# A change to a kernel

A Trainium2 kernel in Tile. Each change is traced through the code before it is run; then its result is given, and at the end why.

## The inputs

From the reference program:

~~~python
D_MODEL = 1024
BATCH = 1
SEQ = 1024
DEPTH = 1
PLE_DIM = 256
NORM_EPS = 1e-6
S5_WIDTH = 512
S5_GROUP = 16
S5_GROUPS = S5_WIDTH // S5_GROUP
S5_STATE = 64
S5_DT_MIN = 1e-3
S5_DT_MAX = 1e-1
LRU_WIDTH = 1280
LRU_HEADS = 10
LRU_HEAD_DIM = LRU_WIDTH // LRU_HEADS
LRU_C = 8.0
CONV_WIDTH = 4
IN_SPLITS = (
    S5_WIDTH,
    2 * S5_WIDTH,
    2 * S5_WIDTH + LRU_WIDTH,
    2 * S5_WIDTH + 2 * LRU_WIDTH,
    2 * S5_WIDTH + 2 * LRU_WIDTH + D_MODEL,
)
IN_COLS = 2 * S5_WIDTH + 2 * LRU_WIDTH + 2 * D_MODEL
kernel_name = 'hybrid_s5_rglru_gated_parallel'
~~~

The reference program's inputs, by name, type and shape:

~~~text
x: float32 [1, 1024, 1024]
p: float32 [1, 1, 1024, 256]
g_pre: float32 [1, 1024]
w_in: float32 [1, 1024, 5632]
s5_a_re: float32 [1, 32, 64]
s5_a_im: float32 [1, 32, 64]
s5_log_dt: float32 [1, 32]
s5_b_re: float32 [1, 32, 64, 16]
s5_b_im: float32 [1, 32, 64, 16]
s5_c_re: float32 [1, 32, 16, 64]
s5_c_im: float32 [1, 32, 16, 64]
s5_d: float32 [1, 512]
w_glu: float32 [1, 512, 1024]
w_bs: float32 [1, 512, 1024]
conv_w: float32 [1, 4, 1280]
conv_b: float32 [1, 1280]
lru_w_a: float32 [1, 10, 128, 128]
lru_b_a: float32 [1, 1280]
lru_w_x: float32 [1, 10, 128, 128]
lru_b_x: float32 [1, 1280]
lru_lambda: float32 [1, 1280]
w_bl: float32 [1, 1280, 1024]
w_out: float32 [1, 1024, 1024]
g_post: float32 [1, 1024]
w_ple: float32 [1, 256, 1024]
w_ple_gate: float32 [1, 1024, 1024]
~~~

## The kernel

This version passes the check below. Parts that the changes do not touch are left out, as marked.

~~~python
import math
from contextlib import ExitStack
import concourse.bass as bass
import concourse.tile as tile
from concourse import mybir
from concourse._compat import with_exitstack
from concourse.masks import make_identity
F32 = mybir.dt.float32
F32R = mybir.dt.float32r
I32 = mybir.dt.int32
AF = mybir.ActivationFunctionType
ALU = mybir.AluOpType
PSUM = bass.MemoryType.PSUM
DRAM = bass.MemoryType.DRAM
P = 128
NT = 1024
HT = 512
ND = 8
NS = 4
NL = 10
EPS = 1e-6
MAGIC = 12582912.0
# ... lines 23 to 25 left out
TWO_PI = (6.28125, 0.0019340515136718750, 1.2552365660667419e-06, -4.6957524e-10)
CPAR = (("g_pre", 8), ("g_post", 8), ("lam", 10), ("b_a", 10), ("b_x", 10), ("conv_b", 10), ("conv_w", 40))
SPAR = (("a_re", 16), ("a_im", 16), ("log_dt", 16), ("d_skip", 32),
        ("b_re", 256), ("b_im", 256), ("c_re", 256), ("c_im", 256))
PARTS = ("A11", "S2", "A12", "S3", "S1", "A22", "S4")
PARTS_EARLY_12 = ("A11", "S2", "A12", "S1", "S3", "S4", "A22")
def weight_plan():
# ... lines 33 to 37 left out
    def cut(c):
        for o in range(0, c[1], 4):
            quads.append(("plain", c, o, min(4, c[1] - o)))
    def col(name, m, ks):
        return [(name, k, m) for k in ks]
    def plain(names):
        for o in range(0, len(names), 8):
            cut(chunk(names[o:o + 8]))
    def pairs(name, rows, nk, gates=None, parts=PARTS):
        h = nk // 2
        lo, hi = range(h), range(h, nk)
        c0 = chunk([b for ks in (lo, hi) for r in rows for b in col(name, r[0], ks)])
        c1 = chunk([b for ks in (lo, hi) for r in rows for b in col(name, r[1], ks)])
        for n, part in enumerate(parts):
            quads.append((part, c0, c1, 4))
            if n == 0 and gates is not None:
# ... lines 54 to 61 stand in the diff
        pairs("w_in", [(8 + m, 18 + m)], ND, m - 1 if m else None, PARTS_EARLY_12)
    pairs("w_in", [(6, 7)], ND, NL - 1)
    for d in range(ND):
        if d == 3:
            for js in ((0, 2), (1, 3)):
                pairs("w_glu", [(4 + j, j) for j in js], NS)
        if d == 0:
            for ks in (range(0, 4), range(4, 8), range(8, 10)):
                plain(col("w_bl", 0, ks) + col("w_bl", 1, ks))
        elif d > 1:
            for ks in (range(0, 8), range(8, 10)):
                plain(col("w_bl", d, ks))
    for d in range(0, ND, 4):
        pairs("w_bs", [(d, d + 1), (d + 2, d + 3)], NS)
    lo, hi = range(4), range(4, 8)
    for cs in ([chunk(col("w_out", m, ks) + col("w_out", m + 1, ks))
                for g in (0, 4) for ks in (lo, hi) for m in (g, g + 2)],
               [chunk(col("w_ple_gate", m, range(ND))) for m in range(ND)]):
        for _ in range(2):
            for c in cs:
# ... lines 82 to 84 left out
class Weights:
    RING = 6
    RAW = 4
    def __init__(self, ctx, tc, src):
        self.nc = tc.nc
        self.src = src
        self.rawp = ctx.enter_context(tc.tile_pool(name="wraw", bufs=self.RAW))
        self.tmp = ctx.enter_context(tc.tile_pool(name="wtmp", bufs=1))
        self.ring = ctx.enter_context(tc.tile_pool(name="wring", bufs=self.RING))
        self.raws = {}
        self.live = [[], []]
# ... lines 96 to 100 left out
        self.pos = 0
    def load(self, c):
        if c[1] == 2:
            t = self.tmp.tile([P, 2 * P], F32, tag="rawg", name=f"wraw{self.loads}")
        else:
            t = self.rawp.tile([P, 8 * P], F32, tag="raw", name=f"wraw{self.loads}")
# ... lines 107 to 109 left out
    def fetch(self, upto):
        while self.fetched <= min(upto, len(QUADS) - 1):
            q = QUADS[self.fetched]
            need = 2 if q[0] == "A11" else 1 if q[0] == "plain" and q[2] == 0 else 0
            small = need == 1 and q[1][1] == 2
            live = self.live[small] = [i for i in self.live[small] if i >= len(self.done)]
            if need + len(live) > (1 if small else self.RAW):
                return
            if need:
                last = self.fetched + (6 if need == 2 else 1 if q[1][1] > 4 else 0)
                last += need == 2 and self.fetched + 1 < len(QUADS) and QUADS[self.fetched + 1][0] == "plain"
                live += [last] * need
                self.raws[self.fetched] = [self.load(c) for c in q[1:1 + need]]
            elif q[0] == "plain":
                self.raws[self.fetched] = self.raws[self.fetched - 1]
            self.fetched += 1
    def sum(self, upto):
        G = self.nc.gpsimd
        while len(self.ready) <= min(upto, len(QUADS) - 1):
            i = len(self.ready)
            self.fetch(i)
            q = QUADS[i]
            s = self.sums
            def add(name, a, b, op, into=None):
                if into is None:
                    s[name] = self.tmp.tile([P, HT], F32, tag=name, name=f"w{name}_{i}")
                else:
                    s[name] = s[into]
                G.tensor_tensor(s[name], s[a], s[b], op)
            if q[0] == "plain":
                _, c, o, n = q
                self.ready.append((self.raws[i][0][:, o * P:(o + n) * P], n))
                continue
            if q[0] == "A11":
                r0, r1 = self.raws[i]
                s.update(A11=r0[:, :HT], A12=r0[:, HT:], A21=r1[:, :HT], A22=r1[:, HT:])
            elif q[0] == "S2":
                add("S1", "A21", "A22", ALU.add)
                add("S2", "S1", "A11", ALU.subtract)
            elif q[0] == "S3":
                add("S3", "A11", "A21", ALU.subtract, "A21")
            elif q[0] == "S4":
                add("S4", "A12", "S2", ALU.subtract, "S2")
            self.ready.append((s[q[0]], 4))
    def make(self, upto):
        nc = self.nc
        while len(self.done) <= min(upto, len(QUADS) - 1):
            i = len(self.done)
            self.sum(i)
            src, n = self.ready[i]
            t = self.ring.tile([P, 2, 4, P], F32R, tag="q", name=f"wq{i}")
            hi = t[:, 0].rearrange("p b m -> p (b m)")[:, :n * P]
            lo = t[:, 1].rearrange("p b m -> p (b m)")[:, :n * P]
            nc.scalar.activation(hi, src, AF.Copy)
            nc.gpsimd.tensor_tensor(lo, src, hi.bitcast(F32), ALU.subtract)
            self.done.append(t)
    def next(self):
        self.make(self.pos)
        t = self.done[self.pos]
# ... lines 169 to 176 stand in the diff
@with_exitstack
def tile_hybrid_trunk(
    ctx: ExitStack,
    tc: tile.TileContext,
    x: bass.AP,
    p: bass.AP,
    w: bass.AP,
    cpar: bass.AP,
    spar: bass.AP,
    out: bass.AP,
):
    nc = tc.nc
    V, S, G, T = nc.vector, nc.scalar, nc.gpsimd, nc.tensor
    const = ctx.enter_context(tc.tile_pool(name="const", bufs=1))
    dram = ctx.enter_context(tc.tile_pool(name="dram", bufs=1, space=DRAM))
    pp = ctx.enter_context(tc.tile_pool(name="pp", bufs=6, space=PSUM))
    px = ctx.enter_context(tc.tile_pool(name="px", bufs=2, space=PSUM))
    W = Weights(ctx, tc, w)
    pages = ctx.enter_context(tc.tile_pool(name="pages", bufs=1))
    page_pool = {i: pages for i in range(14)}
    def page(i, name, dt=F32R):
        return page_pool[i].tile([P, 2 * NT], dt, tag=f"pg{i}", name=name)
    ple_d = dram.tile([ND, P, NT], F32, name="ple_d")
    sgl_d = dram.tile([ND, P, NT], F32, name="sgl_d")
    sgs_d = dram.tile([ND, P, NT], F32, name="sgs_d")
    sil_d = dram.tile([NS, P, NT], F32, name="sil_d")
    ms_d = dram.tile([ND, P, NT], F32, name="ms_d")
    yl_d = dram.tile([NL, P, NT], F32, name="yl_d")
    u_d = dram.tile([NS, 8, 16, 8, P], F32, name="u_d")
    y_d = dram.tile([NS, 8, 16, 8, P], F32, name="y_d")
# ... lines 207 to 212 left out
    ident = cst([P, P], "ident")
    make_identity(nc, ident)
    halfpi = cst([P, 1], "halfpi", math.pi / 2)
    cp_t = cst([P, sum(n for _, n in CPAR)], "cp_t")
    sp8 = cst([P, NL], "sp8")
    nsp8 = cst([P, NL], "nsp8")
    cp = {}
    o = 0
    for nm, n in CPAR:
        cp[nm] = cp_t[:, o:o + n]
        o += n
    gpre, gpost, conv_w, conv_b, b_a, b_x = (
        cp[n] for n in ("g_pre", "g_post", "conv_w", "conv_b", "b_a", "b_x"))
    HALF = [slice(0, HT), slice(HT, NT)]
    def split(hi, lo, src, eng=None):
        S.activation(hi, src, AF.Copy)
        (eng or V).tensor_tensor(lo, src, hi.bitcast(F32), ALU.subtract)
    def three(ps, wb, xb, start, stop, more=False):
        (wh, wl), (xh, xl) = wb, xb
        T.matmul(ps, wh, xh, start=start, stop=False, skip_group_check=more)
        T.matmul(ps, wh, xl, start=False, stop=False, skip_group_check=more)
        T.matmul(ps, wl, xh, start=False, stop=stop, skip_group_check=more)
    def bank(name):
        return pp.tile([P, HT], F32, tag="pp", name=name)
    bg = []
    def tick():
        for g in list(bg):
            if next(g, bg) is bg:
                bg.remove(g)
    def drain():
        while bg:
            tick()
    def plain(nk, rhs, name, halves=(0, 1), wblocks=None):
        ps = {h: bank(f"ps_{name}_{h}") for h in halves}
        k = 0
        while k < nk:
            if wblocks is None:
                W.ahead()
            for wb in (wblocks or W.next()):
                for h in halves:
                    three(ps[h], wb, rhs(k, h), k == 0, k == nk - 1)
                k += 1
# ... lines 255 to 270 stand in the diff
                tick()
        return ps
    def strassen(ops, kh, npr, pool, name, dest, done, early_12=False, post=lambda: None):
        rng = range(npr)
        def run(op, banks, start):
            W.ahead()
            q = W.next()
            for i in rng:
                for k in range(kh):
                    three(banks[i], q[i * kh + k], ops[op](k), start and k == 0, k == kh - 1, not start)
            tick()
        def banks(n):
            return [bank(f"{name}{n}{i}") for i in rng]
        xs = banks("X")
        run("B11", xs, True)
        u2 = pool if isinstance(pool, list) else [
            pool.tile([P, HT], F32, tag=f"u2{i}", name=f"{name}u2{i}", bufs=2 if npr == 1 else 1) for i in rng]
        for i in rng:
            S.activation(u2[i], xs[i], AF.Copy)
        post()
        ys = banks("Y")
        run("T2", ys, True)
# ... lines 293 to 295 left out
        run("B21", xs, False)
        for i in rng:
            done(i, "11", xs[i])
        post()
        mid = [("T3", banks("Z"), "21", "T4"), ("T1", banks("W"), "12", "B22")]
# ... lines 301 to 303 left out
        for n, (op, bs, _, _) in enumerate(mid):
# ... lines 305 to 310 left out
        for n, (_, bs, which, op) in enumerate(mid):
# ... lines 312 to 318 left out
    def build_ops(q, ops, lo_eng):
        q11, q12, q21, q22 = q
        split(*ops["B11"], q11, lo_eng())
        split(*ops["B22"], q22, lo_eng())
        yield
        V.tensor_tensor(q11, q12, q11, ALU.subtract)
        V.tensor_tensor(q12, q22, q12, ALU.subtract)
        V.tensor_tensor(q22, q22, q11, ALU.subtract)
        split(*ops["T2"], q22, lo_eng())
        yield
        split(*ops["B21"], q21, lo_eng())
        V.tensor_tensor(q21, q21, q22, ALU.subtract)
        split(*ops["T3"], q12, lo_eng())
        yield
        split(*ops["T1"], q11, lo_eng())
        split(*ops["T4"], q21, lo_eng())
        yield
    def tok_rstd(pool, ssq, n, name, res, diag=None):
        nch = n // P
        ps = px.tile([P, HT], F32, tag="px", name=f"pst_{name}")
        for c in range(nch):
            T.matmul(ps[:, c:c + 1], ssq[:, c * P:(c + 1) * P], ones[:, 0:1], start=True, stop=True)
        yield
        v = pool.tile([P, 4, ND], F32, tag="rs", name=f"rs_{name}")
        var, r, t, sd = (v[:, i, :nch] for i in range(4))
        V.tensor_scalar(var, ps[:, :nch], 1.0 / (ND * P), EPS, ALU.mult, ALU.add)
        S.activation(sd, var, AF.Sqrt)
        V.reciprocal(r, sd)
        V.tensor_tensor(t, r, r, ALU.mult)
        V.tensor_tensor(t, t, var, ALU.mult)
        V.tensor_scalar(t, t, -0.5, 1.5, ALU.mult, ALU.add)
        V.tensor_tensor(r, r, t, ALU.mult)
        if diag is None:
            diag = pool.tile([P, nch * P], F32, tag="diag", name=f"diag_{name}")
        diag = diag.rearrange("p (c t) -> p c t", c=nch)
        for h in range(n // HT):
# ... lines 355 to 368 stand in the diff
        V.tensor_scalar(kf, x0, LOG2E, MAGIC, ALU.mult, ALU.add)
        V.tensor_scalar(kf, kf, MAGIC, None, ALU.subtract)
        V.scalar_tensor_tensor(x0, kf, -LN2_HI, x0, ALU.mult, ALU.add)
# ... lines 372 to 380 stand in the diff
        V.tensor_scalar(q, sc, 0.5, None, ALU.subtract)
        V.tensor_tensor(m1, m1, q, ALU.add)
        V.tensor_scalar(m1, m1, 2.0, None, ALU.mult)
        return e, m1
    def quarter(t):
        return t.rearrange("p (k n) -> p k n", n=HT)
    tc.swap_default_side()
    s5x = ExitStack()
    sk = s5x.enter_context(tc.tile_pool(name="sk", bufs=1))
# ... lines 390 to 419 stand in the diff
    r8 = sk.tile([P, 16], F32, name="r8")
    sinp = sk.tile([P, 128], F32, name="sinp")
# ... lines 422 to 593 stand in the diff
    wk = s5x.enter_context(tc.tile_pool(name="wk", bufs=1))
    c_re, c_im, c_nim = (g16(cc[:, i]) for i in range(3))
    cosv = cosp.rearrange("p (m i) -> p m i", m=8)
    sinv = sinp.rearrange("p (m i) -> p m i", m=8)
    s5 = {}
    def s5_table(hb):
        i0 = 2 * hb
        tt = wk.tile([P, 2, 2, P], F32, tag="tt", name=f"tt{hb}", bufs=2)
        s5["tt", hb] = tt
        sa = wk.tile([P, 2, 2, 64], F32, tag="sa", name=f"sa{hb}")
        sb = wk.tile([P, 2, 2, 64], F32, tag="sb", name=f"sb{hb}")
        V.memset(tt[:, 0, :, 0:1], 1.0)
        V.memset(tt[:, 1, :, 0:1], 0.0)
        for m in range(7):
            n = 1 << m
            er = cosv[:, m + 1, i0:i0 + 2].unsqueeze(1).unsqueeze(3).to_broadcast([P, 2, 2, n])
            ei = sinv[:, m + 1, i0:i0 + 2].unsqueeze(1).unsqueeze(3).to_broadcast([P, 2, 2, n])
            src = tt[:, :, :, 0:n]
            V.tensor_tensor(sa[:, :, :, :n], src, er, ALU.mult)
            V.tensor_tensor(sb[:, :, :, :n], src, ei, ALU.mult)
            V.tensor_tensor(tt[:, 0, :, n:2 * n], sa[:, 0, :, :n], sb[:, 1, :, :n], ALU.subtract)
            V.tensor_tensor(tt[:, 1, :, n:2 * n], sa[:, 1, :, :n], sb[:, 0, :, :n], ALU.add)
            if m >= 3:
                yield
    def powers(t, hb, sl):
        return t[:, sl, 2 * hb:2 * hb + 2].rearrange("p d i -> p i d").unsqueeze(3)
    def s5_out_weights(hb):
        i0 = 2 * hb
        ca_r, ca_i = (wk.tile([P, 2, 9, 16], F32, tag=f"ca_{n}", name=f"ca_{n}{hb}", bufs=2) for n in "ri")
        s5["ca", hb] = (ca_r, ca_i)
        t9 = wk.tile([P, 4, P], F32, tag="kt", name=f"t9_{hb}").rearrange("p g m -> p (g m)")[:, :288]
        t9 = t9.rearrange("p (i d c) -> p i d c", i=2, d=9)
        pr, pi = (powers(t, hb, slice(0, 9)).to_broadcast([P, 2, 9, 16]) for t in (pw_r, pw_i))
        cr, ci, cn = (t[:, i0:i0 + 2, :].unsqueeze(2).to_broadcast([P, 2, 9, 16]) for t in (c_re, c_im, c_nim))
        G.tensor_tensor(ca_r, pr, cr, ALU.mult)
        G.tensor_tensor(t9, pi, ci, ALU.mult)
        G.tensor_tensor(ca_r, ca_r, t9, ALU.subtract)
        G.tensor_tensor(ca_i, pr, cn, ALU.mult)
        G.tensor_tensor(t9, pi, cr, ALU.mult)
        G.tensor_tensor(ca_i, ca_i, t9, ALU.subtract)
    def s5_main(hb, table):
        b, i0, g0 = hb // 2, 2 * hb, 4 * (hb % 2)
# ... lines 636 to 645 left out
        br, bi = (t[:, i0:i0 + 2, :].unsqueeze(2).to_broadcast([P, 2, 8, 16]) for t in (bb_r, bb_i))
# ... lines 647 to 656 left out
        ps = px.tile([P, HT], F32, tag="px", name=f"pwin{hb}")
# ... lines 658 to 665 left out
        for g2 in range(2):
            ps = px.tile([P, HT], F32, tag="px", name=f"pkt{hb}_{g2}")
# ... lines 668 to 685 left out
        yield
        q = wk.tile([P, 2, 2, P], F32, tag="q", name=f"q{hb}")
        cosb = tt[:, 0].unsqueeze(1).to_broadcast([P, 2, 2, P])
        sinb = tt[:, 1].unsqueeze(1).to_broadcast([P, 2, 2, P])
# ... lines 690 to 692 left out
        V.tensor_tensor(q[:, 1], ta[:, 1], tb[:, 0], ALU.subtract)
        if hb < 7:
            s5_out_weights(hb + 1)
        yield
        qf = q.rearrange("p r i k -> p (r i k)")
        V.tensor_tensor_scan(qf, dec.rearrange("p r i k -> p (r i k)"), qf, 0.0, ALU.mult, ALU.add)
        next(table, None)
# ... lines 700 to 703 left out
        V.tensor_tensor(q[:, 0, :, 1:], ta[:, 0, :, :e], tb[:, 1, :, :e], ALU.subtract)
        V.tensor_tensor(q[:, 1, :, 1:], ta[:, 1, :, :e], tb[:, 0, :, :e], ALU.add)
        yield
        next(table, None)
        ysb = wk.tile([P, 4, P], F32, tag="kt", name=f"ysb{hb}")
        for g2 in range(2):
            ps = px.tile([P, HT], F32, tag="px", name=f"py{hb}_{g2}")
            rows = slice(64 * g2, 64 * g2 + 64)
            for i in range(2):
                gl = 2 * i + g2
                o_ = ps[:, i * P:(i + 1) * P]
                T.matmul(o_, toep[:, gl, :], U[:, gl, :], start=True, stop=False)
                for r, ct_ in enumerate((ca_r, ca_i)):
                    T.matmul(o_, ct_[rows, i, 1:9, :].rearrange("p d c -> p (d c)"), q[rows, r, i, :],
                             start=False, stop=r == 1)
            S.activation(ysb[:, g2::2, :], ps[:, :2 * P].rearrange("p (g k) -> p g k", g=2), AF.Gelu_apprx_tanh)
        for j in range(8):
            nc.sync.dma_start(y_d[b][g0:g0 + 4, :, j, :].rearrange("g c k -> c g k"), ysb[16 * j:16 * j + 16])
# ... lines 722 to 735 stand in the diff
        def dest(i, which):
            return tmp(f"c{which}_{wm}")
        def done(i, which, c):
            row, h = m + int(which[0]) - 1, int(which[1]) - 1
            t = c
            if which == "11" or silu:
                t = tmp(f"sg{which}_{wm}")
            S.activation(t, c, AF.Sigmoid)
            if silu:
                V.tensor_tensor(t, t, c, ALU.mult)
            nc.sync.dma_start(dst[row][:, HALF[h]], t)
        strassen(hop, 4, 1, pool, f"L{wm}", dest, done)
    bg.append(s5_all())
    for m in range(0, ND, 2):
        light(36 + m, m, sgl_d, False, ev, ev_tile)
    for m in range(0, ND, 2):
        light(28 + m, m, sgs_d, False, ev, ev_tile)
    light(4, 0, sil_d, True, ev, ev_tile)
    drain()
    s5x.close()
    lctx = ExitStack()
    l1 = lctx.enter_context(tc.tile_pool(name="l1", bufs=1))
    def lru_pair(m):
        xp = l1.tile([P, NT + 3], F32, tag="xp", name=f"xp{m}")
        c = l1.tile([P, NT], F32, tag="c", name=f"c{m}", bufs=2)
        g = l1.tile([P, NT], F32, tag="g", name=f"g{m}", bufs=2)
        V.memset(xp[:, 0:3], 0.0)
        w_ = [conv_w[:, 4 * m + j:4 * m + j + 1] for j in range(4)]
        def taps(h, js):
            cs = c[:, HALF[h]]
            for j in js:
                xs = xp[:, h * HT + j:h * HT + j + HT]
                if j == 3:
                    V.tensor_scalar(cs, xs, w_[3], conv_b[:, m:m + 1], ALU.mult, ALU.add)
# ... lines 770 to 782 left out
    def lru_rest(m, taps, c, g):
# ... lines 784 to 793 left out
        wb = W.next()
        def gates(h):
            for t, b, bias in ((r, wb[0], b_a), (i, wb[1], b_x)):
                ps = px.tile([P, HT], F32, tag="px", name=f"pg{m}{h}")
# ... lines 798 to 803 left out
        sq = l1.tile([P, NT], F32, tag="sq", name=f"sq{m}")
# ... lines 805 to 807 left out
        S.activation(ta, r, AF.Tanh, scale=sp8[:, m:m + 1])
# ... lines 809 to 811 left out
        S.activation(r, r, AF.Exp, scale=nsp8[:, m:m + 1])
# ... lines 813 to 819 left out
        for _ in range(3 if m < NL - 1 else 1):
# ... lines 821 to 847 left out
        (G if m in (2,) else V).tensor_tensor(yl[m][:, 1], t[:, 1], t[:, 0], ALU.subtract)
# ... lines 849 to 871 left out
        for _ in gen:
# ... lines 873 to 891 left out
    def bl(ds):
# ... lines 893 to 897 left out
        ps = two(NL, ylr, "bl") if len(ds) > 1 else [plain(NL, ylr, f"bl{ds[0]}")]
# ... lines 899 to 905 left out
    drain()
# ... lines 907 to 939 left out
    drain()
# ... lines 941 to 948 left out
    slot = [0, 0]
    todo, late, mls = [], [], []
    def prefetch():
        while len(mls) < min(len(todo), 3):
            _, _, row, h = todo[len(mls)]
# ... lines 954 to 958 left out
        for _ in range(min(n, len(todo))):
# ... lines 960 to 993 left out
    def load_x():
        for i in (11, 12, 13, 14):
            x1p.append(page(i, f"x1{i}", F32).rearrange("p (k n) -> p k n", k=2))
        for k in range(ND):
            nc.sync.dma_start(x1p[k // 2][:, k % 2], x[k * P:(k + 1) * P, :])
# ... lines 999 to 1001 left out
    def out_half(h):
        mix = [quarter(page(15 + 2 * h + q, f"mix{h}{q}", F32)) for q in range(2)]
        ssq = sqp[:, h, :]
        bs = {}
        for n in range(2 * ND):
# ... lines 1007 to 1016 left out
            ps = bs[m]
# ... lines 1018 to 1020 left out
            else:
                sq = sqp[:, 2 + m % 2, :]
# ... lines 1023 to 1026 left out
    def post_half(h, mix, ssq):
        out_ = []
        yield from tok_rstd(po, ssq, HT, f"post{h}", out_)
        rb = out_[0]
# ... lines 1031 to 1037 left out
    def gate_half(h, hl):
        for m in range(ND):
            pl = plp[:, m % 4, :]
            nc.sync.dma_start(pl, ple_d[m][:, HALF[h]])
            ps = plain(ND, lambda k, _: (hl(0, k), hl(1, k)), f"pg{h}{m}", (h,))[h]
            sb = sbp[:, m % 4, :]
# ... lines 1044 to 1048 left out
    drain()
# ... lines 1050 to 1053 left out
    drain()
    bg.append(post_half(1, *m1))
    gate_half(0, x1hl[0])
    drain()
    gate_half(1, x1hl[1])
def kernel(**inputs):
# ... lines 1060 to 1066 left out
    for nm, k, m in BLOCKS:
        if nm in ("w_a", "w_x"):
# ... lines 1069 to 1075 left out
    v = {
# ... lines 1077 to 1086 left out
        "d_skip": np.tile(a["s5_d"][0].reshape(32, 16).T, (8, 1)),
# ... lines 1088 to 1101 left out
    aps = [
        nc.dram_tensor(n, t.shape, mybir.dt.from_np(t.dtype), kind="ExternalInput").ap()
        for n, t in arrays.items()
    ]
    aps.append(nc.dram_tensor("out_t", (NT, NT), F32, kind="ExternalOutput").ap())
# ... lines 1107 to 1110 left out
~~~

## The check

Each version is built for the chip and then run in the instruction-level simulator with its race detector on. The run must end, and the outputs must be finite and agree with the reference within bounds. A version can fail by a data race, a semaphore race, a deadlock, NaN or inf, wrong values, a read of memory that it has not written, or a refusal by the build. The simulator fills memory that was never written with NaN and refuses most reads of bytes that still belong to an earlier tile. Tile gives a tile its slot at its first write; tiles of one tag take their slots in the order in which the code first writes them, while other ready work may be reordered; a deadlock over slots is found when the kernel is built.

## Change 1, to the kernel above

~~~diff
--- before.py
+++ after.py
@@ -54,8 +54,9 @@
                 plain([("w_a", gates, 0), ("w_x", gates, 0)])
     for m in range(0, ND, 2):
         plain(col("w_ple", m, range(2)) + col("w_ple", m + 1, range(2)))
-    for m in range(NS):
-        plain(col("w_in", m, range(ND)))
+    for m in range(0, NS, 2):
+        for ks in (range(4), range(4, ND)):
+            plain(col("w_in", m, ks) + col("w_in", m + 1, ks))
     for m in (36, 38, 40, 42, 28, 30, 32, 34, 4):
         pairs("w_in", [(m, m + 1)], ND)
     for m in range(NL):
@@ -169,8 +170,8 @@
         n = QUADS[self.pos][3]
         self.pos += 1
         return [(t[:, 0, b, :], t[:, 1, b, :]) for b in range(n)]
-    def ahead(self):
-        n = self.pos + self.RING - 2
+    def ahead(self, held=1):
+        n = self.pos + self.RING - 1 - held
         self.make(n)
         self.fetch(n + 8)
         self.sum(n + 2)
@@ -255,16 +256,17 @@
             if wblocks is None:
                 tick()
         return ps
-    def two(nk, rhs, name):
+    def two(nk, rhs, name, pre=lambda k: None):
         ps = [[bank(f"ps_{name}{t}_{h}") for h in range(2)] for t in range(2)]
         for k0 in range(0, nk, 4):
-            W.ahead()
             wb = W.next()
             if k0 + 4 <= nk:
-                W.ahead()
                 wb += W.next()
             n = len(wb) // 2
             for k in range(k0, k0 + n):
+                pre(k)
+                if k % 2 == 0:
+                    W.ahead(2)
                 for t in range(2):
                     for h in range(2):
                         three(ps[t][h], wb[t * n + k - k0], rhs(k, h), k == 0, k == nk - 1)
@@ -355,14 +357,14 @@
             pb = px.tile([P, HT], F32, tag="px", name=f"psb_{name}_{h}")
             for c in range(4):
                 cc = 4 * h + c
-                V.tensor_scalar(diag[:, cc, :], ident, r[:, cc:cc + 1], None, ALU.mult)
+                (G if h else V).tensor_scalar(diag[:, cc, :], ident, r[:, cc:cc + 1], None, ALU.mult)
             yield
             for c in range(4):
                 cc = 4 * h + c
                 T.matmul(pb[:, c * P:(c + 1) * P], ones, diag[:, cc, :], start=True, stop=True)
             res.append(pb)
         yield
-    def pexp(take, src, n, name):
+    def pexp(take, src, n):
         x0, kf, q, e, m1 = (take(n) for _ in range(5))
         si = take(n).bitcast(I32)
         V.tensor_scalar(x0, src, -87.3, 89.0, ALU.max, ALU.min)
@@ -372,9 +374,11 @@
         V.scalar_tensor_tensor(x0, kf, -LN2_LO, x0, ALU.mult, ALU.add)
         V.tensor_scalar(si, kf, 126.0, 8388608.0, ALU.add, ALU.mult)
         sc = si.bitcast(F32)
+        yield
         V.tensor_scalar(q, x0, 1.0 / math.factorial(9), None, ALU.mult)
         for d in range(8, 0, -1):
             V.scalar_tensor_tensor(q, q, 1.0 / math.factorial(d), x0, ALU.add, ALU.mult)
+        yield
         V.scalar_tensor_tensor(e, q, 1.0, sc, ALU.add, ALU.mult)
         V.tensor_scalar(e, e, 2.0, None, ALU.mult)
         V.tensor_tensor(m1, q, sc, ALU.mult)
@@ -390,30 +394,18 @@
     pctx = ExitStack()
     pro = pctx.enter_context(tc.tile_pool(name="pro", bufs=1))
     xt = pro.tile([P, ND, NT], F32, name="xt")
-    sdp = page(9, "sdp", F32)
-    ssq = sdp[:, :NT]
-    pf = page(2, "pf", F32).rearrange("p (k n) -> p k n", k=2)
-    p_hi = page(3, "p_hi").rearrange("p (k n) -> p k n", k=2)
-    p_lo = page(6, "p_lo").rearrange("p (k n) -> p k n", k=2)
-    sqs = page(7, "sqs", F32).rearrange("p (k n) -> p k n", k=2)
-    nc.sync.dma_start(pf[:, 0, :], p[0:P, :])
-    nc.sync.dma_start(pf[:, 1, :], p[P:2 * P, :])
-    W.make(0)
-    nc.sync.dma_start(cp_t, cpar)
-    for k in range(2):
-        nc.sync.dma_start(xt[:, k, :], x[k * P:(k + 1) * P, :])
-    W.make(2)
-    for k in range(2, ND):
-        nc.sync.dma_start(xt[:, k, :], x[k * P:(k + 1) * P, :])
-    for k in range(2):
-        split(p_hi[:, k, :], p_lo[:, k, :], pf[:, k, :])
-    S.activation(ssq, xt[:, 0, :], AF.Square)
-    for k in range(1, ND):
-        sq = sqs[:, k % 2, :]
-        S.activation(sq, xt[:, k, :], AF.Square)
-        V.tensor_tensor(ssq, ssq, sq, ALU.add)
-    for k in range(ND):
-        V.tensor_scalar(xt[:, k, :], xt[:, k, :], gpre[:, k:k + 1], None, ALU.mult)
+    def two_rows(i, name, dt=F32):
+        return page(i, name, dt).rearrange("p (k n) -> p k n", k=2)
+    sdp = two_rows(9, "sdp")
+    ssq = sdp[:, 0]
+    pf, p_hi, p_lo = two_rows(12, "pf"), two_rows(3, "p_hi", F32R), two_rows(6, "p_lo", F32R)
+    sqs = two_rows(7, "sqs")
+    ple_sb = [two_rows(i, f"ple_sb{i}") for i in (4, 5, 13, 8)]
+    scratch = page(2, "scratch", F32)
+    NPAR = sum(n for _, n in SPAR)
+    pt = scratch[:, :NPAR - 512]
+    ET = mybir.EngineType
+    ctx.enter_context(tc.manual_schedule(engines={ET.PE, ET.DVE, ET.Activation, ET.Pool}))
     cc = sk.tile([P, 3, 256], F32, name="cc")
     bb = sk.tile([P, 2, 256], F32, name="bb")
     dd = sk.tile([16, 32, 16], F32, name="dd")
@@ -422,172 +414,242 @@
     cosp = sk.tile([P, 128], F32, name="cosp")
     pw = sk.tile([P, 2, 9, 16], F32, name="pw")
     toep = sk.tile([P, 4, P], F32, name="toep")
+    tq64 = sk.tile([P, 84], F32, name="tq64")
     G.memset(toep, 0.0)
-    sps = [page(4 + j, f"sp{j}", F32) for j in range(2)]
-    spo = [0, 0]
-    def take(n):
-        j = 0 if spo[0] + n <= 2 * NT else 1
-        spo[j] += n
-        assert spo[j] <= 2 * NT
-        return sps[j][:, spo[j] - n:spo[j]]
-    pt = take(sum(n for _, n in SPAR))
-    nc.sync.dma_start(pt, spar)
-    pv = {}
-    o = 0
-    for nm, n in SPAR:
-        pv[nm] = pt[:, o:o + n]
-        o += n
-    def small(n, name):
-        return take(n)
-    ex_in = small(26, "ex_in")
-    V.tensor_copy(ex_in[:, 0:16], pv["log_dt"])
-    V.scalar_tensor_tensor(ex_in[:, 16:26], cp["lam"], -1.0, cp["lam"], ALU.mult, ALU.min)
-    ex1, _ = pexp(take, ex_in, 26, "a")
-    dt = ex1[:, 0:16]
-    el = ex1[:, 16:26]
-    z, z2, lg = small(10, "z"), small(10, "z2"), small(10, "lg")
-    V.tensor_scalar(z, el, 2.0, None, ALU.add)
-    V.reciprocal(z, z)
-    V.tensor_tensor(z, z, el, ALU.mult)
-    V.tensor_tensor(z2, z, z, ALU.mult)
-    V.tensor_scalar(lg, z2, 1.0 / 19.0, None, ALU.mult)
-    for n in (17, 15, 13, 11, 9, 7, 5, 3):
-        V.scalar_tensor_tensor(lg, lg, 1.0 / n, z2, ALU.add, ALU.mult)
-    V.scalar_tensor_tensor(lg, lg, 1.0, z, ALU.add, ALU.mult)
-    V.tensor_scalar(z2, cp["lam"], -1.0, 0.0, ALU.mult, ALU.max)
-    V.scalar_tensor_tensor(lg, lg, 2.0, z2, ALU.mult, ALU.add)
-    V.tensor_scalar(sp8, lg, 8.0, None, ALU.mult)
-    V.tensor_scalar(nsp8, lg, -8.0, None, ALU.mult)
-    mg_in = small(32, "mg_in")
-    V.tensor_tensor(mg_in[:, 0:16], pv["a_re"], dt, ALU.mult)
-    V.tensor_scalar(mg_in[:, 16:32], mg_in[:, 0:16], 8.0, None, ALU.mult)
-    ex2, em2 = pexp(take, mg_in, 32, "b")
-    mag, em1 = ex2[:, 0:16], em2[:, 0:16]
-    V.tensor_copy(r8, ex2[:, 16:32])
-    ph = small(128, "ph")
-    V.tensor_tensor(ph[:, 0:16], pv["a_im"], dt, ALU.mult)
-    for m in range(7):
-        V.tensor_scalar(ph[:, 16 * (m + 1):16 * (m + 2)], ph[:, 0:16], 8.0 * 2 ** m, None, ALU.mult)
-    kq, sn, cs, cosm = (small(128, n) for n in ("kq", "sn", "cs", "cosm"))
-    V.tensor_scalar(kq, ph, 1.0 / (2.0 * math.pi), MAGIC, ALU.mult, ALU.add)
-    V.tensor_scalar(kq, kq, MAGIC, None, ALU.subtract)
-    for c in TWO_PI:
-        V.scalar_tensor_tensor(ph, kq, -c, ph, ALU.mult, ALU.add)
-    V.tensor_scalar(ph, ph, 3.1415925, -3.1415925, ALU.min, ALU.max)
-    S.activation(sn, ph, AF.Sin, scale=0.5)
-    S.activation(cs, ph, AF.Sin, scale=-0.5, bias=halfpi)
-    V.scalar_tensor_tensor(sinp, sn, 2.0, cs, ALU.mult, ALU.mult)
-    V.scalar_tensor_tensor(cosm, sn, -2.0, sn, ALU.mult, ALU.mult)
-    V.tensor_scalar(cosp, cosm, 1.0, None, ALU.add)
-    pw_r, pw_i = pw[:, 0], pw[:, 1]
-    tq = take(64).rearrange("p (d i) -> p d i", d=4)
-    V.memset(pw_r[:, 0, :], 1.0)
-    V.memset(pw_i[:, 0, :], 0.0)
-    V.tensor_tensor(pw_r[:, 1, :], mag, cosp[:, 0:16], ALU.mult)
-    V.tensor_tensor(pw_i[:, 1, :], mag, sinp[:, 0:16], ALU.mult)
-    for n in (1, 2, 4):
-        br = pw_r[:, n:n + 1, :].to_broadcast([P, n, 16])
-        bi = pw_i[:, n:n + 1, :].to_broadcast([P, n, 16])
-        ar, ai = pw_r[:, 1:1 + n, :], pw_i[:, 1:1 + n, :]
-        dr, di = pw_r[:, 1 + n:1 + 2 * n, :], pw_i[:, 1 + n:1 + 2 * n, :]
-        t = tq[:, :n, :]
-        V.tensor_tensor(t, ai, bi, ALU.mult)
-        V.tensor_tensor(dr, ar, br, ALU.mult)
-        V.tensor_tensor(dr, dr, t, ALU.subtract)
-        V.tensor_tensor(t, ai, br, ALU.mult)
-        V.tensor_tensor(di, ar, bi, ALU.mult)
-        V.tensor_tensor(di, di, t, ALU.add)
-    nr, den, zr, zi, tz = (small(16, n) for n in ("nr", "den", "zr", "zi", "tz"))
-    lr, li = pv["a_re"], pv["a_im"]
-    ni = pw_i[:, 1, :]
-    V.tensor_tensor(nr, mag, cosm[:, 0:16], ALU.mult)
-    V.tensor_tensor(nr, nr, em1, ALU.add)
-    V.tensor_tensor(den, lr, lr, ALU.mult)
-    V.tensor_tensor(tz, li, li, ALU.mult)
-    V.tensor_tensor(den, den, tz, ALU.add)
-    V.reciprocal(den, den)
-    V.tensor_tensor(zr, nr, lr, ALU.mult)
-    V.tensor_tensor(tz, ni, li, ALU.mult)
-    V.tensor_tensor(zr, zr, tz, ALU.add)
-    V.tensor_tensor(zr, zr, den, ALU.mult)
-    V.tensor_tensor(zi, ni, lr, ALU.mult)
-    V.tensor_tensor(tz, nr, li, ALU.mult)
-    V.tensor_tensor(zi, zi, tz, ALU.subtract)
-    V.tensor_tensor(zi, zi, den, ALU.mult)
+    def load_x(ks):
+        for k in ks:
+            nc.sync.dma_start(xt[:, k, :], x[k * P:(k + 1) * P, :])
+    W.fetch(0)
+    for k in range(2):
+        for h in range(2):
+            nc.sync.dma_start(pf[:, k, HALF[h]], p[k * P:(k + 1) * P, HALF[h]])
+    nc.sync.dma_start(cp_t, cpar)
+    nc.sync.dma_start(pt, spar[:, :NPAR - 512])
+    W.fetch(1)
+    load_x(range(0, 3))
+    W.fetch(2)
+    load_x(range(3, 6))
+    W.fetch(3)
+    load_x(range(6, 8))
+    W.fetch(7)
+    nc.sync.dma_start(cc[:, :2], spar[:, NPAR - 512:].rearrange("p (r n) -> p r n", r=2))
+    W.make(0)
+    for k in range(2):
+        for h in range(2):
+            split(p_hi[:, k, HALF[h]], p_lo[:, k, HALF[h]], pf[:, k, HALF[h]])
+    W.make(1)
     def g16(t):
         return t.rearrange("p (i c) -> p i c", i=16)
-    bt = g16(take(256))
-    zrb = zr.unsqueeze(2).to_broadcast([P, 16, 16])
-    zib = zi.unsqueeze(2).to_broadcast([P, 16, 16])
+    pw_r, pw_i = pw[:, 0], pw[:, 1]
     bb_r, bb_i = g16(bb[:, 0]), g16(bb[:, 1])
-    V.tensor_tensor(bb_r, g16(pv["b_re"]), zrb, ALU.mult)
-    V.tensor_tensor(bt, g16(pv["b_im"]), zib, ALU.mult)
-    V.tensor_tensor(bb_r, bb_r, bt, ALU.subtract)
-    V.tensor_tensor(bb_i, g16(pv["b_im"]), zrb, ALU.mult)
-    V.tensor_tensor(bt, g16(pv["b_re"]), zib, ALU.mult)
-    V.tensor_tensor(bb_i, bb_i, bt, ALU.add)
-    V.tensor_copy(cc[:, 0], pv["c_re"])
-    V.tensor_copy(cc[:, 1], pv["c_im"])
-    V.tensor_scalar(cc[:, 2], pv["c_im"], -1.0, None, ALU.mult)
-    V.tensor_tensor(
-        dd, ident[:16, :16].unsqueeze(1).to_broadcast([16, 32, 16]),
-        pv["d_skip"][:16].unsqueeze(2).to_broadcast([16, 32, 16]), ALU.mult)
-    ple_sb = page(8, "ple_sb", F32).rearrange("p (k n) -> p k n", n=HT)
-    n = 0
-    for m in range(0, ND, 2):
-        wb = W.next()
-        W.ahead()
-        for q in range(2):
-            ps = plain(2, lambda k, h: (p_hi[:, k, HALF[h]], p_lo[:, k, HALF[h]]), f"ple{m + q}",
-                       wblocks=wb[2 * q:2 * q + 2])
+    def s5_params():
+        used = [NPAR - 512]
+        def take(n):
+            used[0] += n
+            assert used[0] <= 2 * NT
+            return scratch[:, used[0] - n:used[0]]
+        pv = {}
+        o = 0
+        for nm, n in SPAR[:-2]:
+            pv[nm] = pt[:, o:o + n]
+            o += n
+        ex_in = take(26)
+        V.tensor_copy(ex_in[:, 0:16], pv["log_dt"])
+        V.scalar_tensor_tensor(ex_in[:, 16:26], cp["lam"], -1.0, cp["lam"], ALU.mult, ALU.min)
+        ex1, _ = yield from pexp(take, ex_in, 26)
+        dt = ex1[:, 0:16]
+        el = ex1[:, 16:26]
+        yield
+        z, z2, lg = take(10), take(10), take(10)
+        V.tensor_scalar(z, el, 2.0, None, ALU.add)
+        V.reciprocal(z, z)
+        V.tensor_tensor(z, z, el, ALU.mult)
+        V.tensor_tensor(z2, z, z, ALU.mult)
+        V.tensor_scalar(lg, z2, 1.0 / 19.0, None, ALU.mult)
+        for n in (17, 15, 13, 11, 9, 7, 5, 3):
+            V.scalar_tensor_tensor(lg, lg, 1.0 / n, z2, ALU.add, ALU.mult)
+        yield
+        V.scalar_tensor_tensor(lg, lg, 1.0, z, ALU.add, ALU.mult)
+        V.tensor_scalar(z2, cp["lam"], -1.0, 0.0, ALU.mult, ALU.max)
+        V.scalar_tensor_tensor(lg, lg, 2.0, z2, ALU.mult, ALU.add)
+        V.tensor_scalar(sp8, lg, 8.0, None, ALU.mult)
+        V.tensor_scalar(nsp8, lg, -8.0, None, ALU.mult)
+        yield
+        mg_in = take(32)
+        V.tensor_tensor(mg_in[:, 0:16], pv["a_re"], dt, ALU.mult)
+        V.tensor_scalar(mg_in[:, 16:32], mg_in[:, 0:16], 8.0, None, ALU.mult)
+        ex2, em2 = yield from pexp(take, mg_in, 32)
+        mag, em1 = ex2[:, 0:16], em2[:, 0:16]
+        V.tensor_copy(r8, ex2[:, 16:32])
+        yield
+        ph = take(128)
+        V.tensor_tensor(ph[:, 0:16], pv["a_im"], dt, ALU.mult)
+        for m in range(7):
+            V.tensor_scalar(ph[:, 16 * (m + 1):16 * (m + 2)], ph[:, 0:16], 8.0 * 2 ** m, None, ALU.mult)
+        yield
+        kq, sn, cs, cosm = (take(128) for _ in range(4))
+        V.tensor_scalar(kq, ph, 1.0 / (2.0 * math.pi), MAGIC, ALU.mult, ALU.add)
+        V.tensor_scalar(kq, kq, MAGIC, None, ALU.subtract)
+        for c in TWO_PI:
+            V.scalar_tensor_tensor(ph, kq, -c, ph, ALU.mult, ALU.add)
+        V.tensor_scalar(ph, ph, 3.1415925, -3.1415925, ALU.min, ALU.max)
+        S.activation(sn, ph, AF.Sin, scale=0.5)
+        S.activation(cs, ph, AF.Sin, scale=-0.5, bias=halfpi)
+        yield
+        V.scalar_tensor_tensor(sinp, sn, 2.0, cs, ALU.mult, ALU.mult)
+        V.scalar_tensor_tensor(cosm, sn, -2.0, sn, ALU.mult, ALU.mult)
+        V.tensor_scalar(cosp, cosm, 1.0, None, ALU.add)
+        yield
+        tq = tq64[:, :64].rearrange("p (d i) -> p d i", d=4)
+        V.memset(pw_r[:, 0, :], 1.0)
+        V.memset(pw_i[:, 0, :], 0.0)
+        V.tensor_tensor(pw_r[:, 1, :], mag, cosp[:, 0:16], ALU.mult)
+        V.tensor_tensor(pw_i[:, 1, :], mag, sinp[:, 0:16], ALU.mult)
+        for n in (1, 2, 4):
+            yield
+            br = pw_r[:, n:n + 1, :].to_broadcast([P, n, 16])
+            bi = pw_i[:, n:n + 1, :].to_broadcast([P, n, 16])
+            ar, ai = pw_r[:, 1:1 + n, :], pw_i[:, 1:1 + n, :]
+            dr, di = pw_r[:, 1 + n:1 + 2 * n, :], pw_i[:, 1 + n:1 + 2 * n, :]
+            t = tq[:, :n, :]
+            V.tensor_tensor(t, ai, bi, ALU.mult)
+            V.tensor_tensor(dr, ar, br, ALU.mult)
+            V.tensor_tensor(dr, dr, t, ALU.subtract)
+            V.tensor_tensor(t, ai, br, ALU.mult)
+            V.tensor_tensor(di, ar, bi, ALU.mult)
+            V.tensor_tensor(di, di, t, ALU.add)
+        yield
+        nr, den, zr, zi, tz = (take(16) for _ in range(5))
+        lr, li = pv["a_re"], pv["a_im"]
+        ni = pw_i[:, 1, :]
+        V.tensor_tensor(nr, mag, cosm[:, 0:16], ALU.mult)
+        V.tensor_tensor(nr, nr, em1, ALU.add)
+        V.tensor_tensor(den, lr, lr, ALU.mult)
+        V.tensor_tensor(tz, li, li, ALU.mult)
+        V.tensor_tensor(den, den, tz, ALU.add)
+        V.reciprocal(den, den)
+        yield
+        V.tensor_tensor(zr, nr, lr, ALU.mult)
+        V.tensor_tensor(tz, ni, li, ALU.mult)
+        V.tensor_tensor(zr, zr, tz, ALU.add)
+        V.tensor_tensor(zr, zr, den, ALU.mult)
+        yield
+        V.tensor_tensor(zi, ni, lr, ALU.mult)
+        V.tensor_tensor(tz, nr, li, ALU.mult)
+        V.tensor_tensor(zi, zi, tz, ALU.subtract)
+        V.tensor_tensor(zi, zi, den, ALU.mult)
+        bt = g16(take(256))
+        zrb = zr.unsqueeze(2).to_broadcast([P, 16, 16])
+        zib = zi.unsqueeze(2).to_broadcast([P, 16, 16])
+        yield
+        V.tensor_tensor(bb_r, g16(pv["b_re"]), zrb, ALU.mult)
+        V.tensor_tensor(bt, g16(pv["b_im"]), zib, ALU.mult)
+        V.tensor_tensor(bb_r, bb_r, bt, ALU.subtract)
+        yield
+        V.tensor_tensor(bb_i, g16(pv["b_im"]), zrb, ALU.mult)
+        V.tensor_tensor(bt, g16(pv["b_re"]), zib, ALU.mult)
+        V.tensor_tensor(bb_i, bb_i, bt, ALU.add)
+        yield
+        V.tensor_scalar(cc[:, 2], cc[:, 1], -1.0, None, ALU.mult)
+        V.tensor_tensor(
+            dd, ident[:16, :16].unsqueeze(1).to_broadcast([16, 32, 16]),
+            pv["d_skip"][:16].unsqueeze(2).to_broadcast([16, 32, 16]), ALU.mult)
+    prep = s5_params()
+    def prep_steps(n):
+        for _ in range(n):
+            next(prep, None)
+    prep_steps(3)
+    def square(k):
+        S.activation(sqs[:, k % 2] if k else ssq, xt[:, k, :], AF.Square)
+        if k == ND - 1:
             for h in range(2):
-                sb = ple_sb[:, n % 4, :]
-                if n % 2:
-                    V.tensor_copy(sb, ps[h])
-                else:
-                    S.activation(sb, ps[h], AF.Copy)
-                nc.sync.dma_start(ple_d[m + q][:, HALF[h]], sb)
-                n += 1
+                V.tensor_tensor(ssq[:, HALF[h]], ssq[:, HALF[h]], sqs[:, k % 2, HALF[h]], ALU.add)
+        elif k:
+            V.tensor_tensor(ssq, ssq, sqs[:, k % 2], ALU.add)
+        if 0 < k < ND - 1:
+            prep_steps(1)
+    def ple(m, wb):
+        ps = plain(2, lambda k, h: (p_hi[:, k, HALF[h]], p_lo[:, k, HALF[h]]), f"ple{m}", wblocks=wb)
+        sb = ple_sb[m // 2][:, m % 2]
+        for h in range(2):
+            S.activation(sb[:, HALF[h]], ps[h], AF.Copy)
+        nc.sync.dma_start(ple_d[m], sb)
+    rb = []
+    stats = tok_rstd(pro, ssq, NT, "pre", rb, sdp[:, 1])
+    after = {0: (0,), 1: (1, 2), 2: (3,), 3: (4, 5), 4: (6,), 5: (7,)}
+    for m in range(ND):
+        if m % 2 == 0:
+            wb = W.next()
+        if m == ND - 1:
+            next(stats)
+        ple(m, wb[2 * (m % 2):2 * (m % 2) + 2])
+        for k in after.get(m, ()):
+            square(k)
+        if m in (1, 4):
+            W.make(2 + m // 4)
+        if m == ND - 2:
+            W.make(5)
+    for _ in stats:
+        pass
     hq = {n: [quarter(page(i0 + j, f"h{n}{j}")) for j in range(2)]
           for n, i0 in (("B11", 0), ("B21", 4), ("B12", 10), ("B22", 12))}
-    rb = []
-    for _ in tok_rstd(pro, ssq, NT, "pre", rb, sdp[:, NT:]):
-        pass
-    for k in range(ND):
-        for h in range(2):
-            V.tensor_tensor(xt[:, k, HALF[h]], xt[:, k, HALF[h]], rb[h], ALU.mult)
-            hi, lo = hq[f"B{1 + k // 4}{1 + h}"]
-            split(hi[:, k % 4, :], lo[:, k % 4, :], xt[:, k, HALF[h]], G if (2 * k + h) % 3 == 2 else V)
     def hplain(k, h):
         hi, lo = hq[f"B{1 + k // 4}{1 + h}"]
         return hi[:, k % 4, :], lo[:, k % 4, :]
-    for m in range(NS):
-        ps = plain(ND, hplain, f"u{m}")
+    def h_hi(k):
         for h in range(2):
-            up = pro.tile([P, 8, 64], F32, tag=f"up{h}", name=f"up{h}_{m}")
-            S.activation(up.rearrange("p j k -> p k j"), ps[h].rearrange("p (k j) -> p k j", j=8), AF.Copy)
-            nc.sync.dma_start(
-                u_d[m].rearrange("g c j k -> (g c) j k")[:, :, 64 * h:64 * h + 64], up)
-    hops = {}
-    for n, i0 in (("T2", 2), ("T3", 6), ("T1", 8)):
-        hops[n] = [quarter(page(i0 + j, f"h{n}{j}")) for j in range(2)]
-    cnt = [0]
-    def alt():
-        cnt[0] += 1
-        return G if cnt[0] % 3 == 0 else V
-    for k in range(4):
-        q11, q12, q21, q22 = (xt[:, 4 * (a // 2) + k, HALF[a % 2]] for a in range(4))
-        V.tensor_tensor(q11, q12, q11, ALU.subtract)
-        V.tensor_tensor(q12, q22, q12, ALU.subtract)
-        V.tensor_tensor(q22, q22, q11, ALU.subtract)
-        V.tensor_tensor(q21, q21, q22, ALU.subtract)
-        for n, q in (("T2", q22), ("T3", q12), ("T1", q11)):
-            split(hops[n][0][:, k, :], hops[n][1][:, k, :], q, alt())
-    hops["T4"] = [quarter(page(10 + j, f"hT4{j}")) for j in range(2)]
-    for k in range(4):
-        split(hops["T4"][0][:, k, :], hops["T4"][1][:, k, :], xt[:, 4 + k, HALF[0]], alt())
-    for n in ("B11", "B21", "B22"):
-        hops[n] = hq[n]
+            xs = xt[:, k, HALF[h]]
+            V.scalar_tensor_tensor(xs, xs, gpre[:, k:k + 1], rb[h], ALU.mult, ALU.mult)
+            S.activation(hplain(k, h)[0], xs, AF.Copy)
+    def h_build(k):
+        if k == 0:
+            h_hi(0)
+        if k + 1 < ND:
+            h_hi(k + 1)
+        for h in range(2):
+            hi, lo = hplain(k, h)
+            (G if h else V).tensor_tensor(lo, xt[:, k, HALF[h]], hi.bitcast(F32), ALU.subtract)
+    def u_pair(m, pre):
+        ps = two(ND, hplain, f"u{m}", pre)
+        for t in range(2):
+            for h in range(2):
+                up = pro.tile([P, 8, 64], F32, tag=f"up{h}", name=f"up{h}_{m + t}")
+                S.activation(up.rearrange("p j k -> p k j"), ps[t][h].rearrange("p (k j) -> p k j", j=8), AF.Copy)
+                nc.sync.dma_start(
+                    u_d[m + t].rearrange("g c j k -> (g c) j k")[:, :, 64 * h:64 * h + 64], up)
+    u_pair(0, h_build)
+    def t_build():
+        yield
+        for n, i0 in (("T2", 2), ("T3", 6), ("T1", 8)):
+            hops[n] = [quarter(page(i0 + j, f"h{n}{j}")) for j in range(2)]
+        for k in range(4):
+            E = G if k == 3 else V
+            q11, q12, q21, q22 = (xt[:, 4 * (a // 2) + k, HALF[a % 2]] for a in range(4))
+            E.tensor_tensor(q11, q12, q11, ALU.subtract)
+            E.tensor_tensor(q12, q22, q12, ALU.subtract)
+            E.tensor_tensor(q22, q22, q11, ALU.subtract)
+        yield
+        for n, a in (("T2", 3), ("T3", 1), ("T1", 0)):
+            for k in range(4):
+                split(hops[n][0][:, k, :], hops[n][1][:, k, :], xt[:, 4 * (a // 2) + k, HALF[a % 2]],
+                      G if k % 2 else V)
+                if k % 2:
+                    yield
+        hops["T4"] = [quarter(page(10 + j, f"hT4{j}")) for j in range(2)]
+        for k in range(4):
+            q = xt[:, 4 + k, HALF[0]]
+            V.tensor_tensor(q, q, xt[:, 4 + k, HALF[1]], ALU.subtract)
+            split(hops["T4"][0][:, k, :], hops["T4"][1][:, k, :], q, G if k % 2 else V)
+    hops = {n: hq[n] for n in ("B11", "B21", "B22")}
+    def t_after_prep():
+        for _ in prep:
+            next(prep, None)
+            next(prep, None)
+            yield
+        yield from t_build()
+    bg.append(t_after_prep())
+    u_pair(2, lambda k: None)
+    drain()
     hop = {n: (lambda k, t=t: (t[0][:, k, :], t[1][:, k, :])) for n, t in hops.items()}
     pctx.close()
     ev = s5x.enter_context(tc.tile_pool(name="ev", bufs=2))
@@ -722,14 +784,12 @@
         for _ in table:
             pass
     def s5_all():
+        yield from s5_table(0)
+        s5_out_weights(0)
+        yield
         for hb in range(8):
             table = s5_table(hb + 1) if hb < 7 else iter(())
             yield from s5_main(hb, table)
-    for _ in s5_table(0):
-        pass
-    s5_out_weights(0)
-    ET = mybir.EngineType
-    ctx.enter_context(tc.manual_schedule(engines={ET.PE, ET.DVE, ET.Activation, ET.Pool}))
     def ev_tile(name):
         return ev.tile([P, HT], F32, tag="c", name=name, bufs=4)
     def light(wm, m, dst, silu, pool, tmp):
~~~

### Trace

Step 1. Hunks in order.
- `weight_plan`: w_in blocks for u are listed by pairs of m and halves of k.
- `ahead(held=1)`: the look-ahead depends on the held ring tiles (tag "q", 6 slots).
- `two`: gains `pre`, drops two `W.ahead()` calls, adds `W.ahead(2)` on even k; 4 pp banks.
- `tok_rstd`: the diag of h=1 moves to Pool.
- `pexp`: becomes a generator, loses `name`.
- Prologue: pages 2, 4, 5, 8, 12, 13 reassigned, `tq64` added to sk, `manual_schedule` entered early, parameter work in `s5_params`, u in pairs, T operands in `t_build` run from `bg`.
- `s5_all`: takes over `s5_table(0)` and `s5_out_weights(0)`.

Step 2. Does the weight order match its consumer? Each ple chunk has 4 blocks, so quads 0–3. The u plan gives chunks of 8 cut in two: quad 4 is m=0, k 0–3; quad 5 is m=1, k 0–3; 6 and 7 are k 4–7; 8–11 repeat for m=2, 3. In `two`, k0=0 joins quads 4 and 5, n=4, and `wb[t * n + k - k0]` picks quad 4 for t=0 and quad 5 for t=1. At k0=4 it is quads 6 and 7. The indices agree.

Step 3. Can the ring of 6 be overrun now that every engine but SP is in program order? Ple: `W.make(0)`, `(1)`, then `make(2)` at m=1, `make(3)` at m=4, `make(5)` at m=6; that is tiles 0–5 in six fresh slots. u_pair(0): two `next` calls give pos=6; `ahead(2)` gives n=6+6-1-2=9, so tiles 6–9 take the slots of 0–3, whose ple matmuls were written earlier. At k=4 pos=8, n=11: the slots of 4 and 5, whose last matmuls are at k=3. u_pair(2): pos=10, n=13, the slots of 6 and 7; later pos=12, n=15, the slots of 8 and 9, finished at its k=3. With two held and four ahead the count is exactly six. For bl with nk=10 the last trip holds one quad, so n=pos+3 is within the ring.

Step 4. Does `fetch` leave a missing raw? `fetch(0)` to `fetch(3)` put four chunks in RAW=4; `fetch(7)` finds 1+4 > 4 and returns. `make(5)` at m=6 has 4 done, so `live` empties and quad 4 loads, with last=5; quad 5 takes `raws[4]`. At u_pair(0), k=0, done is 10: `fetch(17)` loads quad 10 (live [11]) and the A11 of quad 12 (2+1 ≤ 4). At the first strassen `ahead` the live pair ends at 18 and the next A11 at 19 fits 2+2. No KeyError arises.

Step 5. Scratch: NPAR is 48+32+1024=1104, so 592 start used. Added: 26+156+30+32+192+128+512+80+256=1412, giving 2004 ≤ 2048; tq's 64 would not fit and lives in `tq64`. `SPAR[:-2]` sums to 592, and `cc[:, :2]` is loaded from columns 592 on, c_re then c_im, before `cc[:, 2]` negates c_im. Every `pv` key used is present.

Step 6. Can page 10 deadlock? `hT4` takes pages 10 and 11, which hold B12, read by `hplain(k, 1)` for k<4 in u_pair(2). `t_after_prep` runs in `bg` during that call. Ticks: the shown `tick()` sits in the `for k` body, eight per `two`. `s5_params` has 20 yields; `prep_steps(3)` and six in `square` use 9. Ticks 1–4 take yields 10–12, 13–15, 16–18, then 19, 20 and the end. Tick 5 meets the first `yield` of `t_build`; tick 6 does the subtractions; ticks 7 and 8 do T2. T3, T1 and T4 are left to `drain()`, after the last matmul of u_pair(2). No cycle.

Step 7. Other page reuse. Page 2: `scratch` is last read in the end of prep, at tick 4, before T2's first write at tick 7. Page 3 (`p_hi`), 6 (`p_lo`), 7 (`sqs`) and 9 (`sdp`, diag) are all read before u_pair(0). Page 8 is `ple_sb[3]`, freed by its DMA. Pages 4, 5, 13 are ple_sb, page 12 is `pf`; B21 and B22 are first written at k=4, after the ple evacuations. In-order waits point only backwards.

Step 8. Values. `h_hi` scales by gpre and rb in one op; the old code did it in two. `ssq` is formed from raw xt, and `after` covers k=0..7 by m=5, so `next(stats)` at m=7 sees all squares. `h_build(k)` builds hi of k+1 early and lo of k before the matmuls read k. T4 subtracts `xt[:, 4 + k, HALF[1]]`, which by then is q22-q11 as before. xt is changed at tick 6, when u_pair(2) reads only hq.

Step 9. Operand rules. The Trainium skill's PSUM page bars GpSimd from PSUM and allows VectorE one PSUM tensor. Pool writes diag, lo and q from SBUF only; `scalar_tensor_tensor` in `h_hi` has only `rb[h]` in PSUM. The two rb tiles fill px's two slots until u_pair(0) ends; pst is read before psb1 needs its slot, and no prep segment uses px. pp: u_pair takes 4 of 6, evacuated by ACT before the next four.

Step 10. `s5_all` runs table 0 and output weights 0 before `s5_main(0)`, so `s5["tt", 0]` and `s5["ca", 0]` exist; `drain()` finishes it before `s5x.close()`. The kt tile t9 is read by Pool before any later kt.

Step 11. Names. `g16`, `pw_r`, `bb_r`, `r8` stay in the outer scope; `alt` and `take` do not, and whether left-out lines use them is not shown. The second `load_x` is defined after the first is used.

Step 12. Space in the prologue, in bytes: pages 114688, ring 24576, raw 16384, wtmp 5120, const about 1476 (ones taken as 512), sk 11792 including 336 new, pro 36992; about 211028 against the ≈208 KiB that the SBUF page gives as usable. It fits by less than 2 KiB. The later wk and ev total cannot be formed from the printed lines; growth there is about 336.

Step 13. Nothing found fails. The riskiest access is T4's first write to page 10 under in-order queues; `drain()` after `u_pair(2, ...)`, with eight ticks against the yields counted, closes it. Residual doubt is the 336 bytes in the later phase and unseen names. The forecast is a pass.

Verdict before the run: it passes the check (chance of passing: 83 in 100).

### Result

The version passed the check.

## Why change 1 passed

A near version deadlocked:

~~~text
DeadlockException: Deadlock detected!
Tile wraw33_3318 (needed by I-3319, InstDMACopy from kernel.py::109) is waiting for a slot of tag 'rawg' of pool 'wtmp' (bufs=1); all of that tag's slots are held by wraw30_3147.
Tile wq10_478 (needed by I-479, InstActivation from kernel.py::164) is waiting for a slot of tag 'q' of pool 'wring' (bufs=6); all of that tag's slots are held by wq4_380, wq5_383, wq6_462, wq7_465, wq8_470, wq9_473.
Tile wraw11_565 (needed by I-566, InstDMACopy from kernel.py::109) is waiting for a slot of tag 'raw' of pool 'wraw' (bufs=4); all of that tag's slots are held by wraw10_563, wraw7_476, wraw8_481, wraw9_483.
[cut]
~~~

From that version to this one:

~~~diff
--- before.py
+++ after.py
@@ -171,6 +171,6 @@
         self.pos += 1
         return [(t[:, 0, b, :], t[:, 1, b, :]) for b in range(n)]
-    def ahead(self):
-        n = self.pos + self.RING - 2
+    def ahead(self, held=1):
+        n = self.pos + self.RING - 1 - held
         self.make(n)
         self.fetch(n + 8)
@@ -267,5 +267,5 @@
                 pre(k)
                 if k % 2 == 0:
-                    W.ahead()
+                    W.ahead(2)
                 for t in range(2):
                     for h in range(2):
~~~

The tightest place is the six-slot "q" ring in `two`. At k=0 of `u_pair(0)` two quads, 4 and 5, are held and `pos` is 6. `W.ahead(2)` gives n=6+6-1-2=9, so tiles 4 to 9 fill exactly six slots. Tiles 10 and 11 are asked for only at k=4, when the matmuls on 4 and 5 stand earlier in the program.

The near version called `W.ahead()` there, with `n = self.pos + self.RING - 2`, so n=10. Its message says the same: wq10, needed by an InstActivation, waits while wq4 to wq9 hold all slots. The cycle is likely this: quads 4 and 5 are still needed by the matmuls of k=2 and 3. Those need `h_hi(2)` and `h_hi(3)`, whose activations come from later `pre` calls. `manual_schedule` keeps Activation in order, so they stand behind the write of wq10. The raw and rawg waits are likely consequences.

The deciding rule comes from code and message: when the held quads' matmuls need work queued behind the prefetch, held quads plus quads made ahead may not exceed RING before the held quads' last matmuls are issued. Tile finds such a deadlock while building, so no program reaches a chip.

The trace in hindsight. Step 3 decided it: "two held and four ahead the count is exactly six", the count the near version exceeds by one. Step 13 instead ranks T4's page 10 as riskiest; that closes too, since the recount gives 20 yields, nine used, and T2 at ticks 7 and 8.

Step 4, "At the first strassen `ahead` the live pair ends at 18": the A11 of quad 19 is loaded earlier, at k=4 of `u_pair(0)`, where n=11, 12 quads are done and `fetch(19)` finds that 2+2 fits; no raw is missing either way. Step 7, "B21 and B22 are first written at k=4": `h_build(3)` calls `h_hi(4)`, so it is trip k=3. Step 9, "until u_pair(0) ends": `rb` is last read by `h_hi(7)` in `h_build(6)`. Step 12, "const about 1476": CPAR sums to 96, so const gives 1492 before padding, with `ones` taken as 512, and the total is about 211100; the margin stays less than 2 KiB.

Steps 11 and 12 left unseen names and later space open; the pass settles both for the build.

To carry over. When a consumer begins to hold two ring tiles at once under in-order engines, recount held plus prefetched tiles against the ring size at the first trip, and check whether releasing a held tile needs work queued behind the prefetch.
